# A change to a kernel

A Trainium2 kernel in raw Bass. Each change is traced through the code before it is run; then its result is given, and at the end why.

## The inputs

From the reference program:

~~~python
D_MODEL = 2048
BATCH = 1
SEQ = 256
DEPTH = 2
CHUNK = 64
EPS = 1e-6
N_BRANCH = 3
BRANCH_WIDTH = D_MODEL // 2
S5_WIDTH = BRANCH_WIDTH
S5_GROUP = 16
S5_GROUPS = S5_WIDTH // S5_GROUP
S5_STATE = 64
S5_BLOCK = 128
SSD_INNER = BRANCH_WIDTH
SSD_HEAD_DIM = 64
SSD_HEADS = SSD_INNER // SSD_HEAD_DIM
SSD_GROUPS = 2
SSD_STATE = 128
SSD_CONV = 4
SSD_CONV_DIM = SSD_INNER + 2 * SSD_GROUPS * SSD_STATE
ATT_HEAD_DIM = 64
ATT_HEADS = BRANCH_WIDTH // ATT_HEAD_DIM
ATT_KV_HEADS = 4
ATT_REP = ATT_HEADS // ATT_KV_HEADS
ATT_WIDTH = ATT_HEADS * ATT_HEAD_DIM
ATT_KV_WIDTH = ATT_KV_HEADS * ATT_HEAD_DIM
WINDOW = 128
WINDOW_CHUNKS = WINDOW // CHUNK
ROT_DIM = ATT_HEAD_DIM // 4
ROPE_THETA = 500000.0
IN_SIZES = (S5_WIDTH, S5_WIDTH, SSD_INNER, SSD_CONV_DIM, SSD_HEADS,
            ATT_WIDTH, ATT_KV_WIDTH, ATT_KV_WIDTH, ATT_WIDTH, N_BRANCH * D_MODEL)
D_IN = sum(IN_SIZES)
kernel_name = "hybrid_s5_ssd_swa_gated_trunk"
~~~

The reference program's inputs, by name, type and shape:

~~~text
x: float32 [1, 256, 2048]
norm_w: float32 [2, 2048]
w_in: float32 [2, 2048, 13328]
s5_a_re: float32 [2, 64, 64]
s5_a_im: float32 [2, 64, 64]
s5_b_re: float32 [2, 64, 64, 16]
s5_b_im: float32 [2, 64, 64, 16]
s5_c_re: float32 [2, 64, 16, 64]
s5_c_im: float32 [2, 64, 16, 64]
s5_d: float32 [2, 1024]
s5_log_dt: float32 [2, 64]
s5_w_glu: float32 [2, 1024, 1024]
s5_b_glu: float32 [2, 1024]
ssd_conv_w: float32 [2, 4, 1536]
ssd_conv_b: float32 [2, 1536]
ssd_dt_bias: float32 [2, 16]
ssd_a_log: float32 [2, 16]
ssd_d: float32 [2, 16]
ssd_norm_w: float32 [2, 1024]
att_q_norm: float32 [2, 64]
att_k_norm: float32 [2, 64]
att_sinks: float32 [2, 16]
w_branch: float32 [2, 3, 1024, 2048]
w_out: float32 [2, 2048, 2048]
~~~

## The kernel

This version passes the check below. Parts that the changes do not touch are left out, as marked.

~~~python
import math
from contextlib import ExitStack
import numpy as np
import concourse.bass as bass
from concourse import mybir
F32 = mybir.dt.float32
F32R = mybir.dt.float32r
ALU = mybir.AluOpType
ACT = mybir.ActivationFunctionType
AX = mybir.AxisListType
P = 128
D_MODEL, TOK, DEPTH = 2048, 256, 2
# ... lines 13 to 55 left out
def constants():
# ... lines 57 to 66 left out
    rot = np.zeros((P, P))
    half = HD // 8
    for h in (0, HD):
        for i in range(half):
            rot[h + half + i, h + i] = -1.0
            rot[h + i, h + half + i] = 1.0
    put("rot", rot)
# ... lines 74 to 82 left out
    cos, sin = np.ones((P, TOK)), np.zeros((P, TOK))
    for h in (0, HD):
        for i in range(half):
            for r in (h + i, h + half + i):
                cos[r], sin[r] = np.cos(ang[:, i]), np.sin(ang[:, i])
    put("cos", cos)
# ... lines 89 to 98 left out
    def mark(self, ins, name):
        self.seen.append(name)
        ins.then_inc(self.sem, 1)
        return ins
# ... lines 103 to 107 left out
def program(nc, x, norm_w, params, consts, bdense, stream, xs_out, order):
    with ExitStack() as ctx:
        def sem(name):
            return ctx.enter_context(nc.semaphore(name))
# ... lines 112 to 115 left out
        def sb(name, shape, dt=F32):
            n = 4
            for d in shape[1:]:
                n *= d
            o = top[0]
            top[0] += (n + 31) // 32 * 32
            return at(name, shape, dt, o)
# ... lines 123 to 134 left out
        kt = sb("kt", [P, 2, TOK])
# ... lines 136 to 141 left out
        s5p = sb("s5p", [P, 4, ST])
        pw = sb("pw", [P, LAG + 1, 2, ST])
        turn_hi = sb("turn_hi", [P, ST], F32R)
        dta = sb("dta", [P, 2, 2, 16])
# ... lines 146 to 151 stand in the diff
        prod2 = at("prod2", [P, 2, TOK], F32, o_proj + (SG + 4) * TOK * 4)
        state = at("state", [P, 2, 4, CH], F32, o_proj + (SG + 6) * TOK * 4)
        xc = sb("xc", [P, TOK])
# ... lines 155 to 162 left out
        qh = sb("qh", [P, TOK])
        rq = sb("rq", [P, TOK])
        rv = sb("rv", [P, TOK])
        tq = rq
# ... lines 167 to 177 left out
        bw = sb("bw", [P, 2, TOK])
# ... lines 179 to 199 left out
        kk = al("kk", [P, 4, 2 * TOK])
# ... lines 201 to 210 left out
        tg = al("tg", [P, 2, 2, TOK])
# ... lines 212 to 216 left out
        mm = ctx.enter_context(nc.psum_tensor("mm", [P, 2, 512], F32))
# ... lines 218 to 220 left out
        b5 = ctx.enter_context(nc.psum_tensor("b5", [P, 512], F32))
        b6 = ctx.enter_context(nc.psum_tensor("b6", [P, 512], F32))
# ... lines 223 to 234 left out
        pair_done = sem("pair_done")
# ... lines 236 to 271 left out
                s = Steps(sem({"P": "pe", "V": "vec", "A": "act", "G": "pool"}[e] + {"L": "_layer", "M": "_mix", "S": "_s5"}[kind]),
                          None if order is None else order[kind + e])
                steps[kind + e] = s
        LP, LV, LA, LG = (steps["L" + e] for e in "PVAG")
        MP, MV, MA, MG = (steps["M" + e] for e in "PVAG")
        SP, SV, SA, SGp = (steps["S" + e] for e in "PVAG")
        def C(name, w=None):
            a, n = CC[name]
            return cst[:, a:a + (w or n)]
        def PR(name, a=0, n=1):
            o = PP[name][0] + a
            return par[:, o:o + n]
# ... lines 284 to 298 left out
            def wait(self, s, name, back=0):
                self.e.wait_ge(s.sem, self.b[s] + (s.place(name) - back * s.n))
# ... lines 301 to 304 left out
        def _(e):
# ... lines 306 to 316 left out
            def load(nb, j):
                e.wait_ge(pair_done, nb + (j + 1 + SPLIT))
                e.dma_start(raw[:, j % RAW, :], stream[nb + (j + RAW)]).then_inc(landed[j % RAW], 16)
            with e.Fori(0, DEPTH) as L:
# ... lines 321 to 337 left out
                for j in range(N_IN):
                    load(nb, j)
                    if j == 8:
                        W.wait(LA, "lam_t")
# ... lines 342 to 415 left out
        def _(e):
# ... lines 417 to 432 left out
            def s5_tile(L, I, more, between):
# ... lines 434 to 447 left out
                W.wait(SA, "cos", 1)
# ... lines 449 to 500 left out
                W.wait(SP, "C", 1)
# ... lines 502 to 512 left out
            with e.Fori(0, DEPTH) as L:
# ... lines 514 to 531 left out
                W.wait(LP, "k_rot")
                W.settle()
                with e.Fori(0, 4) as I:
                    def parameters(c):
# ... lines 536 to 538 left out
                        W.wait(MA, "end", 2)
# ... lines 540 to 586 left out
                e.wait_ge(pair_done, e.snap(L * N_LAYER + N_BR + SPLIT))
# ... lines 588 to 592 left out
                W.wait(LP, "ss")
# ... lines 594 to 603 left out
        def _(e):
            W = Where(e)
            for s in (LA, MA, SA):
# ... lines 607 to 610 left out
            def hi(nb, j):
# ... lines 612 to 615 left out
                e.activation(w_hi[:, j % RAW, :], raw[:, j % RAW, :], ACT.Copy).then_inc(hi_done, 1)
# ... lines 617 to 621 left out
            def part(n, done, count, half=ta):
                e.wait_ge(pair_done, done)
                e.wait_ge(joined, count)
                W.settle()
                e.activation(half[:], mm[:, n % 2, 0:256], ACT.Copy).then_inc(lo_part, 1)
            def inv_sqrt(S_, name, out, logs, v, wait):
                wait()
                S_.mark(e.activation(logs, v, ACT.Ln), name + "_ln")
                W.wait(S_, name + "_ln")
                S_.mark(e.activation(out, logs, ACT.Exp, scale=-0.5), name + "_r")
            def split_x(L, q):
                e.wait_ge(x_w, L * 16 + (4 * q + 4))
                e.activation(h_hi[:, 4 * q:4 * q + 4, :], proj[:, 32 + 4 * q:36 + 4 * q, :], ACT.Copy).then_inc(x_hi, 1)
# ... lines 635 to 649 left out
            with e.Fori(0, DEPTH) as L:
                W.layer(L)
                nb = start(L, 0)
                for n in range(16):
                    hi(nb, n + LEAD)
                    if n == 0:
                        inv_sqrt(LA, "rs", rstd[:], sv[:, 1, :], sv[:, 0, :], lambda: W.wait(LV, "rs_v"))
                        e.wait_ge(par_in, e.snap((L + 1) * 16))
                        LA.mark(e.activation(sp[:, 0, :], PR("log_dt", 0, ST), ACT.Exp), "s5_dt")
                        LA.mark(e.activation(sd[:, 6, 0:16], PR("a_log", 0, 16), ACT.Exp), "exp_a")
                        LA.mark(e.activation(bgh[:], PR("b_glu", 0, BT), ACT.Copy, scale=0.5), "bgh")
                        W.wait(LV, "s5_ax")
                        LA.mark(e.activation(sp[:, 2, :], sp[:, 1, :], ACT.Tanh, scale=0.5), "s5_tanh")
                    if n == 1:
# ... lines 664 to 670 stand in the diff
                        W.wait(LP, "cs")
                        LA.mark(e.activation(csr[0:16, :], b7[0:16, 0:TOK], ACT.Copy), "cs_row")
                        LA.mark(e.activation(csb[:, 0:2, :], b7[:, TOK:TOK + 32].rearrange("p (a b) -> p a b", a=2), ACT.Copy, scale=-1.0), "cs_own")
                        LA.mark(e.activation(csb[:, 2, :], b7[:, TOK + 32:TOK + 48], ACT.Copy), "cs_rest")
# ... lines 675 to 682 stand in the diff
                        t = n - 5
                        W.wait(LV, f"bc_conv{t}_3")
                        if t >= 2:
                            W.wait(LV, f"bc_silu{t - 2}")
                        LA.mark(e.activation(bt[:, t % 2, :], kk[:, 2, 0:TOK] if t % 2 == 0 else kk[:, 2, TOK:], ACT.Tanh, scale=0.5), f"bc_tanh{t}")
                    if n == 9:
                        inv_sqrt(LA, "k", kk[:, 0, :], kk[:, 1, :], kk[:, 3, :], lambda: W.wait(LV, "k_v"))
                    if n == 15:
                        W.wait(LV, "k_fin")
                        e.dma_start(kscr.rearrange("a p t -> p a t"), kt[:]).then_inc(k_out, 16)
                        LA.mark(e.activation(small[:, 12:13], C("half_pi"), ACT.Copy), "prep_end")
                def sines():
                    W.wait(SGp, "frac")
                    W.wait(SV, "q2", 1)
                    SA.mark(e.activation(tab[:, 1, :], tB[:], ACT.Sin, scale=TWO_PI), "sin")
                    SA.mark(e.activation(tab[:, 0, :], tB[:], ACT.Abs), "abs")
                    W.wait(SA, "abs")
                    SA.mark(e.activation(tab[:, 0, :], tab[:, 0, :], ACT.Sin, scale=-TWO_PI, bias=C("half_pi")), "cos")
# ... lines 701 to 703 left out
                def gelu_tanh():
                    W.wait(SV, "g5b")
                    SA.mark(e.activation(t5[:], t5[:], ACT.Tanh, scale=GELU), "g5t")
                e.wait_ge(x_out, e.snap((L + 1) * 64))
                W.settle()
                with e.Fori(0, 4) as I:
# ... lines 710 to 712 left out
                    for s in range(8):
                        part(s, nb[0] + (s + 3), nj + s)
# ... lines 715 to 720 left out
                with e.Fori(0, 4) as I:
# ... lines 722 to 725 left out
                    def gate(g, tok):
                        if tok == 0:
                            e.wait_ge(gate_sum, gb + (g + 1))
                        else:
                            e.wait_ge(pair_done, nb[0] + (QUAD * g + QUAD + SPLIT))
                        e.wait_ge(spilled[tok], sb0 + 16 * g)
                        e.activation(gt[:, tok, :], mm[:, tok, :], ACT.Tanh, scale=rhalf[:, tok:tok + 1]).then_inc(gated, 1)
                    for c in range(2):
# ... lines 734 to 736 left out
                        def decay_exp():
                            W.wait(MV, "dd1")
                            MA.mark(e.activation(ex[:], ex[:], ACT.Exp), "ex")
                        def att_exp():
                            W.wait(MV, "es")
                            for h in range(2):
                                for b, (lo_c, hi_c) in enumerate(((0, 128), (128, 384))):
                                    q = 2 * b + h
                                    MA.mark(e.activation(pr[:, h, lo_c:hi_c], pr[:, h, lo_c:hi_c], ACT.Exp, bias=small[:, 4 + q:5 + q],
                                                         accum_out=small[:, 16 + q:17 + q]), f"pe{b}{h}")
                            MA.mark(e.activation(small[:, 20:24], small[:, 20:24], ACT.Exp), "pes")
                        def att_norm():
                            W.wait(MV, "rden")
                            for h in range(2):
                                for b, (lo_c, hi_c) in enumerate(((0, 128), (128, 384))):
                                    q = 28 + 2 * b + h
                                    MA.mark(e.activation(pr[:, h, lo_c:hi_c], pr[:, h, lo_c:hi_c], ACT.Copy, scale=small[:, q:q + 1]), f"pn{b}{h}")
                        def pt_out(h):
                            W.wait(MP, "A2")
                            MA.mark(e.activation(pt[:, h], (b5, b6)[h][:, 0:384], ACT.Copy), f"pt{h}")
                        for t in range(6):
                            s = 6 * c + t
                            if t == 0:
                                W.wait(MV, "qh", 1)
                                MA.mark(e.activation(tq[:], proj[:, bass.ds(i + Q, 1), :], ACT.Square), "q_sq")
                            if t == 4:
                                att_exp()
# ... lines 764 to 777 stand in the diff
                                W.wait(MV, "conv3")
                                W.wait(MP, "ys", 1)
                                MA.mark(e.activation(tt[:], xc[:], ACT.Tanh, scale=0.5), "xc_tanh")
# ... lines 781 to 784 left out
                            if t == 4:
                                MA.mark(e.activation(tz[:], proj[:, bass.ds(i + Z, 1), :], ACT.Tanh, scale=0.5), "tz")
                                MA.mark(e.activation(ta[:], proj[:, bass.ds(i + AG, 1), :], ACT.Tanh, scale=0.5), "ta")
                            if s == 11:
                                gelu_tanh()
                            if t == 5:
                                W.wait(MV, "yatt")
                                W.settle()
                                MA.mark(e.activation(ys[:, bass.ds(i + AG, 1), :], proj[:, bass.ds(i + Q, 1), :], ACT.Copy), "end")
# ... lines 794 to 802 left out
                def sg_tanh(j):
# ... lines 804 to 806 left out
                    LA.mark(e.activation(tsg[:, j % 2], proj[:, SG + 2 * j:SG + 2 * j + 2, :], ACT.Tanh, scale=0.5), f"sg_t{j}")
                def ssd_hi(q):
                    W.wait(LV, f"ssd_w{q}")
                    LA.mark(e.activation(ys[:, XS + 2 * q:XS + 2 * q + 2, :], proj[:, Z + 2 * q:Z + 2 * q + 2, :], ACT.Copy), f"ssd_hi{q}")
                def glu_hi(j):
                    W.wait(LV, f"glu_y{j}")
                    LA.mark(e.activation(ys[:, SG + 2 * j:SG + 2 * j + 2, :], proj[:, 2 * j:2 * j + 2, :], ACT.Copy), f"glu_hi{j}")
                nj = e.snap(L * N_JOIN + 33)
# ... lines 815 to 820 stand in the diff
                    if 1 <= n < 5:
                        q = n - 1
                        if q >= 2:
# ... lines 824 to 826 left out
                    if n == 5:
                        inv_sqrt(LA, "ssd", acc[:, 0, 0:TOK], nrm[:, 1, :], nrm[:, 0, :], lambda: W.wait(LV, "ssd_v"))
                    if n == 7:
                        sg_tanh(0)
# ... lines 831 to 844 stand in the diff
                            ssd_hi(2)
                            ssd_hi(3)
                        else:
                            glu_hi(j - 1)
                def merge_hi(B):
                    for half in range(2):
                        W.wait(LP, f"turn{B}{half}")
                        LA.mark(e.activation(h_hi[:, 4 * B + 2 * half:4 * B + 2 * half + 2, :],
                                             (b4, b5)[half][:].rearrange("p (m t) -> p m t", m=2), ACT.Copy, scale=0.5), f"mhi{B}{half}")
# ... lines 854 to 871 left out
                for j in range(4):
                    if j < 3:
                        hi(nb, j + LEAD)
                    else:
                        for q in range(3):
                            e.wait_ge(h_free, passed_by + (q + 1))
                            e.wait_ge(x_w, next_w + (4 * q + 4))
                            e.activation(h_hi[:, 4 * q:4 * q + 4, :], proj[:, 32 + 4 * q:36 + 4 * q, :], ACT.Copy).then_inc(x_hi, 1)
# ... lines 880 to 884 left out
                e.activation(h_hi[:, 12:16, :], proj[:, 44:48, :], ACT.Copy).then_inc(x_hi, 1)
                hi(nb, 3 + LEAD)
        @block.vector
        def _(e):
# ... lines 889 to 895 left out
                                ALU.subtract).then_inc(lo_done, 1)
            def tt_(out, a, b, op):
                return e.tensor_tensor(out, a, b, op)
# ... lines 899 to 909 stand in the diff
                W.wait(S, nm + "_n4")
            S_A = {LV: LA, MV: MA}
            def join(out, n, count, order=lambda a: a, half=ta):
                e.wait_ge(lo_part, count)
                W.settle()
                tt_(out, order(half[:]), order(mm[:, n % 2, 256:512]), ALU.add).then_inc(joined, 1)
# ... lines 916 to 941 left out
            with e.Fori(0, DEPTH) as L:
                W.layer(L)
                count = [0]
                def chain(ins, name=None):
                    name = name or f"c{count[0]}"
                    count[0] += 1
                    LV.mark(ins, name)
                    W.wait(LV, name)
                def S(k):
                    return sp[:, k, :]
                a_re, a_im = PR("a_re", 0, ST), PR("a_im", 0, ST)
# ... lines 953 to 1010 left out
                c_re = PR("c_re", 0, ST * 16).rearrange("p (j h) -> p j h", h=16)
                c_im = PR("c_im", 0, ST * 16).rearrange("p (j h) -> p j h", h=16)
# ... lines 1013 to 1016 left out
                def c_gamma(part):
                    if part == 0:
# ... lines 1019 to 1021 left out
                    else:
                        chain(tt_(cb, c_re, g_im, ALU.mult))
                        chain(tt_(c_re, c_im, g_re, ALU.mult))
                        chain(e.scalar_tensor_tensor(c_im, cb, -1.0, c_re, ALU.mult, ALU.subtract))
# ... lines 1026 to 1040 stand in the diff
                    chain(e.tensor_scalar(flat(dta[:, 1]), D(7), 0.5, None, ALU.mult))
                    chain(e.scalar_tensor_tensor(dta[:, 0], D(7).rearrange("p (a b) -> p a b", a=2), -1.0,
                                                 sd[:, 6, 0:16].unsqueeze(1).broadcast_to([P, 2, 16]), ALU.mult, ALU.mult), "dta")
                def conv(dst, src, wcol, S_, nm):
                    S_.mark(e.tensor_scalar(dst, src, wcol(3), wcol(4), ALU.mult, ALU.add), nm + "0")
                    for sft in range(1, 4):
                        W.wait(S_, nm + f"{sft - 1}")
                        S_.mark(e.scalar_tensor_tensor(dst[:, sft:TOK], src[:, 0:TOK - sft], wcol(3 - sft), dst[:, sft:TOK],
                                                       ALU.mult, ALU.add), nm + f"{sft}")
                def bc_dst(t):
                    return kk[:, 2, 0:TOK] if t % 2 == 0 else kk[:, 2, TOK:]
                ktf = flat(kt[:])
                def twice(a):
                    return a.unsqueeze(1).broadcast_to([P, 2, TOK])
# ... lines 1055 to 1058 left out
                def two(a):
                    return a.rearrange("p (a b) -> p a b", a=2)
                nb = e.snap(L * N_LAYER)
                for n in range(16):
# ... lines 1063 to 1065 left out
                    e.wait_ge(pair_done, nb + (n + 3))
                    if n == 0:
                        lo(nb, LEAD)
                        W.wait(LP, "ss")
                        LV.mark(e.tensor_scalar(sv[:, 0, :], b4[:, 0:TOK], 1.0 / D_MODEL, EPS, ALU.mult, ALU.add), "rs_v")
                        newton(LV, "rs", rstd[:], sv[:, 1, :], sv[:, 0, :])
                    bank = (by, bs)[n - 2][:, 0:TOK] if n in (2, 3) else mm[:, n % 2, 0:256]
                    if n < 4:
                        LV.mark(tt_(proj[:, BC + n, :], bank, rstd[:], ALU.mult), f"in{n}")
                    elif n < 6:
                        LV.mark(tt_(kt[:, n - 4, :], bank, rstd[:], ALU.mult), "k_raw" if n == 5 else "in4")
# ... lines 1077 to 1084 left out
                    if n == 5:
                        W.wait(LP, "dt_t")
                        for g in range(4):
                            rows = slice(32 * g, 32 * g + 16)
                            ins = tt_(sv[rows, 0, :], b6[rows, 0:256], rstd[rows, :], ALU.mult)
# ... lines 1090 to 1094 left out
                    if n == 4:
                        W.wait(LP, "rtok")
                        chain(e.tensor_copy(rtok[:], b5[:, 0:2]), "rtok")
                        chain(e.tensor_scalar(rhalf[:], rtok[:], 0.5, None, ALU.mult), "rhalf")
                    if n == 2:
                        s5_gamma()
# ... lines 1101 to 1107 stand in the diff
                                    f"dt_x{t}")
                        W.wait(LV, "dt_x1")
                        chain(e.scalar_tensor_tensor(D(1), D(0), -1.0, D(0), ALU.mult, ALU.max), "dt_abs")
                    if 6 <= n < 10:
                        t = n - 6
                        W.wait(LA, f"bc_tanh{t}")
                        LV.mark(e.scalar_tensor_tensor(proj[:, BC + t, :], bt[:, t % 2, :], 1.0, bc_dst(t), ALU.add, ALU.mult), f"bc_silu{t}")
                    if 4 <= n < 8:
                        t = n - 4
                        W.wait(LV, f"in{t}")
# ... lines 1118 to 1131 stand in the diff
                            b = (b4, b5)[g]
                            tri = C("tri", P)
# ... lines 1134 to 1146 stand in the diff
                def s5_halves(I, more):
                    v = b4[:].rearrange("p (a b) -> p a b", a=2)
                    w2, st2 = prod2[:], state[:].rearrange("p r j c -> p r (j c)")
                    def table(k):
                        return tab[:, k, :].unsqueeze(1).broadcast_to([P, 2, TOK])
                    def taps():
                        W.wait(SP, "KV")
                        W.wait(SP, "C", 1)
                        SV.mark(tt_(kb[:].rearrange("p t (g h) -> p t g h", g=8),
                                    bs[:, 256:256 + LAG * 16].rearrange("p (t h) -> p t h", t=LAG).unsqueeze(2).broadcast_to([P, LAG, 8, 16]),
                                    C("bmask").unsqueeze(1).unsqueeze(3).broadcast_to([P, LAG, 8, 16]), ALU.mult), "kb")
                    def back():
                        W.wait(SA, "cos")
# ... lines 1160 to 1172 left out
                    def forth():
                        W.wait(SV, "wim")
                        W.wait(SP, "C", 1)
# ... lines 1176 to 1182 left out
                    def out():
                        W.wait(SP, "C")
# ... lines 1185 to 1223 left out
                with e.Fori(0, 4) as I:
# ... lines 1225 to 1228 left out
                    for c in range(2):
# ... lines 1230 to 1243 left out
                        def st_make():
                            W.wait(MA, "ex")
                            MV.mark(tt_(ex[:], ex[:], gm[:, bass.ds(I // 2, 1), :].broadcast_to([P, 2, 384]), ALU.mult), "ST")
                        def att_scores():
# ... lines 1248 to 1258 left out
                            MV.mark(e.scalar_tensor_tensor(by_head(4), by_head(0), -1.0, nsink, ALU.mult, ALU.min), "nm")
                            W.wait(MV, "nm")
                            MV.mark(tt_(by_head(20), by_head(4), nsink, ALU.subtract), "es")
                        def att_sum():
                            W.wait(MA, "pes")
                            MV.mark(tt_(small[:, 24:28], small[:, 20:24], small[:, 16:20], ALU.add), "den")
                            W.wait(MV, "den")
                            W.wait(MA, "pn11", 1)
                            MV.mark(e.reciprocal(small[:, 28:32], small[:, 24:28]), "rden")
                        for t in range(6):
                            s = 6 * c + t
                            if t == 0:
# ... lines 1271 to 1275 left out
                                W.wait(MA, "xc_tanh")
                                MV.mark(e.scalar_tensor_tensor(xc[:], tt[:], 1.0, xc[:], ALU.add, ALU.mult), "xc")
                                decays()
                            if t == 1:
                                W.wait(MP, "q_rot")
                                MV.mark(e.tensor_scalar(rv[:], b7[:, 0:256], 1.0 / HD, EPS, ALU.mult, ALU.add), "q_v")
# ... lines 1282 to 1287 left out
                                W.wait(MV, "qh", 1)
# ... lines 1289 to 1318 left out
                            if t == 5:
                                W.wait(MA, "tz")
                                MV.mark(e.scalar_tensor_tensor(tz[:], tz[:], 1.0, slot(Z), ALU.add, ALU.mult), "zb")
                                W.wait(MA, "ta")
# ... lines 1323 to 1333 left out
                                W.wait(MA, "end")
# ... lines 1335 to 1350 left out
                for n in range(12):
# ... lines 1352 to 1354 left out
                    else:
# ... lines 1356 to 1362 left out
                        W.wait(LA, f"glu_t{2 * j + 1}")
# ... lines 1364 to 1367 left out
                    if n == 5:
# ... lines 1369 to 1371 left out
                        W.wait(LP, "ssd_ss3")
                        LV.mark(e.tensor_scalar(nrm[:, 0, :], b4[:, 0:256], 1.0 / BW, EPS, ALU.mult, ALU.add), "ssd_v")
                    if n == 6:
                        newton(LV, "ssd", acc[:, 0, 0:TOK], nrm[:, 1, :], nrm[:, 0, :])
                    if n in (6, 7):
                        for m in range(4 * n - 24, 4 * n - 20):
                            LV.mark(e.scalar_tensor_tensor(proj[:, Z + m, :], proj[:, Z + m, :], PR("ssd_norm", m), acc[:, 0, 0:TOK],
# ... lines 1379 to 1382 left out
                    if n >= 8:
                        LV.mark(e.scalar_tensor_tensor(tg[:, j % 2], tg[:, j % 2], 1.0, proj[:, 2 * j:2 * j + 2, :], ALU.add, ALU.mult), f"glu_a{j}")
                        W.wait(LV, f"glu_a{j}")
                        W.wait(LV, f"sg_b{j}")
                        LV.mark(e.scalar_tensor_tensor(proj[:, 2 * j:2 * j + 2, :], tg[:, j % 2], 0.125, proj[:, pairs, :],
                                                       ALU.mult, ALU.mult), f"glu_y{j}")
# ... lines 1389 to 1391 left out
                def branch(n, tok):
                    B, slot = n // 3, n % 3
                    if tok == 0:
                        e.wait_ge(branch_sum, e.snap(L * N_GROUP + (n + 1)))
                        e.wait_ge(gate_in[n % 2], e.snap((L * (N_GROUP // 2) + (n // 2 + 1)) * 16))
                    else:
                        e.wait_ge(pair_done, nb + (2 * n + 2 + SPLIT))
                    if slot == 0 and B:
                        W.wait(LP, f"turn{B - 1}1")
                    if slot == 2:
                        W.wait(LV, f"br_a{n - 1}{tok}")
                    LV.mark(e.scalar_tensor_tensor((tmp if slot else acc)[:, tok, :], gin[:, n % 2, tok, :], 1.0, mm[:, tok, :],
                                                   ALU.add, ALU.mult), f"br_p{n}{tok}")
                    if slot:
                        W.wait(LV, f"br_p{n}{tok}")
                        LV.mark(tt_(acc[:, tok, :], acc[:, tok, :], tmp[:, tok, :], ALU.add), f"br_a{n}{tok}")
                def merge_lo(B):
                    for half in range(2):
                        W.wait(LA, f"mhi{B}{half}")
                        to = slice(4 * B + 2 * half, 4 * B + 2 * half + 2)
                        LV.mark(e.scalar_tensor_tensor(h_lo[:, to, :], (b4, b5)[half][:].rearrange("p (m t) -> p m t", m=2), 0.5,
# ... lines 1413 to 1420 stand in the diff
                    lo(nb, 2 * n + 1 + LEAD)
                    if n % 3 == 2:
                        merge_lo(n // 3)
                W.settle()
                e.wait_ge(nw_pad, 1)
                with e.Fori(0, 3) as I:
                    nb = e.snap(L * N_LAYER + N_OUT + I * 4)
                    e.wait_ge(x_back, e.snap((L + 1) * 16))
                    for j in range(4):
                        e.wait_ge(pair_done, nb + (j + 3))
                        x_tile = flat(proj[:, bass.ds(I * 4 + j, 1), :])
                        tt_(x_tile, mm[:, j % 2, 0:256], flat(x_old[:, bass.ds(I * 4 + j, 1), :]), ALU.add).then_inc(x_part, 1)
                        e.wait_ge(x_part, e.snap(L * 16 + I * 4 + (j + 1)))
                        W.settle()
                        tt_(x_tile, x_tile, mm[:, j % 2, 256:512], ALU.add).then_inc(x_new, 1)
# ... lines 1436 to 1442 left out
                for j in range(4):
# ... lines 1444 to 1447 left out
                    e.wait_ge(pair_done, nb + (j + 3))
                    tt_(proj[:, 12 + j, :], mm[:, j % 2, 0:256], x_old[:, 12 + j, :], ALU.add).then_inc(x_part, 1)
                    e.wait_ge(x_part, made + (13 + j))
                    W.settle()
                    tt_(proj[:, 12 + j, :], proj[:, 12 + j, :], mm[:, j % 2, 256:512], ALU.add).then_inc(x_new, 1)
# ... lines 1453 to 1463 left out
        def _(e):
            W = Where(e)
            for s in (LP, MP, SP):
                e.sem_inc(s.sem, 2 * s.n)
            e.sem_inc(pair_done, SPLIT)
# ... lines 1469 to 1472 left out
            def pair(nb, j, before=None, after=None, out=None, both=True):
                e.wait_ge(lo_done, nb + (j + 1 + RAW))
                for k in range(KT):
# ... lines 1476 to 1478 left out
                    if not both:
                        ins = prod3(mm[:, j % 2, 0:256] if out is None else out, w_hi[:, j % RAW, w], w_lo[:, j % RAW, w], h_hi[:, k, :], h_lo[:, k, :],
                                    k == 0, k == KT - 1)
                        continue
                    e.matmul(mm[:, j % 2, :], w_hi[:, j % RAW, w], h_both[:, k].rearrange("p a t -> p (a t)"), start=k == 0, stop=False)
                    ins = e.matmul(mm[:, j % 2, 256:512], w_lo[:, j % RAW, w], h_hi[:, k, :], start=False, stop=k == KT - 1)
                    if after and k % 4 == 3 and k < KT - 1:
                        ins.then_inc(after, 1)
                ins.then_inc(pair_done, 1)
            def units(nb, j, sides, before=None):
                e.wait_ge(lo_done, nb + (j + 1 + RAW))
                for a in (1, 0) if before else (0, 1):
# ... lines 1491 to 1493 left out
                    for k in range(BT):
                        w = slice((a * BT + k) * P, (a * BT + k + 1) * P)
                        ins = prod3(mm[:, j % 2, a * 256:a * 256 + 256], w_hi[:, j % RAW, w], w_lo[:, j % RAW, w],
                                    xhi[:, k, :], xlo[:, k, :], k == 0, k == BT - 1)
                ins.then_inc(pair_done, 1)
            def block(nb, j, sides, first, last, free, done, before=None):
                e.wait_ge(lo_done, nb + (j + 1 + RAW))
                for tok in range(2):
# ... lines 1502 to 1504 left out
                    for k in range(QUAD):
# ... lines 1506 to 1509 left out
                        e.matmul(mm[:, tok, :], xhi[:, rows], w_lo[:, j % RAW, w], start=first and k == 0, stop=False)
                        e.matmul(mm[:, tok, :], xhi[:, rows], w_hi[:, j % RAW, w], start=False, stop=False)
                        ins = e.matmul(mm[:, tok, :], xlo[:, rows], w_hi[:, j % RAW, w], start=False, stop=last and k == QUAD - 1)
                    if last and tok == 0:
                        ins.then_inc(done, 1)
                ins.then_inc(pair_done, 1)
            with e.Fori(0, DEPTH) as L:
# ... lines 1517 to 1522 left out
                for n in range(16):
# ... lines 1524 to 1530 left out
                    if n in (6, 7):
# ... lines 1532 to 1537 left out
                        ins.then_inc(pair_done, 1)
                    else:
                        pair(nb, n, first if n == 0 else None, both=False, out=(by, bs)[n - 2][:, 0:TOK] if n in (2, 3) else None)
                    if n == 1:
                        e.wait_ge(const_in, 16)
                        e.wait_ge(x_sum, xs)
                        LP.mark(e.matmul(b4[:, 0:TOK], C("ones"), ssum[:], start=True, stop=True), "ss")
                    if n == 3:
                        W.wait(LV, "rs_n4")
                        for t in range(2):
                            ins = e.matmul(b5[:, t:t + 1], rstd[:, t * P:t * P + P], C("ident", 1), start=True, stop=True)
                        LP.mark(ins, "rtok")
                    if n == 4:
                        e.wait_ge(par_in, e.snap((L + 1) * 16))
                        W.settle()
                        for k4 in range(0, KT, 4):
                            for side in (h_lo, h_hi):
                                for g in range(4):
                                    k = k4 + g
# ... lines 1557 to 1569 stand in the diff
                            ins = e.transpose(b5[:, h * P:h * P + P], pw[:, 2 * h:2 * h + 2].rearrange("p t r s -> p (t r s)"), C("ident"))
# ... lines 1571 to 1577 stand in the diff
                        for b in range(2):
                            e.matmul(b7[0:16, b * P:b * P + P], dta[:, 0, b, :], C("tri", P), start=True, stop=True)
                        e.matmul(b7[:, TOK:TOK + 32], C("tri", P), dta[:, 0].rearrange("p a b -> p (a b)"), start=True, stop=True)
                        LP.mark(e.matmul(b7[:, TOK + 32:TOK + 48], C("strict"), dta[:, 0, 0, :], start=True, stop=True), "cs")
                    if n == 12:
                        W.wait(LV, "bc_silu3")
                        W.wait(LA, "lam_t")
                        for g in range(2):
# ... lines 1586 to 1594 stand in the diff
                    def kv():
                        e.wait_ge(s5_w, e.snap((L * 8 + i + 1) * 144))
                        e.wait_ge(s5_u, e.snap((L * 8 + i + 1) * 128))
                        W.wait(SGp, "bw3")
# ... lines 1599 to 1605 left out
                        for r in range(2):
                            for j in range(4):
                                for g in range(2):
                                    rows = slice(64 * g, 64 * g + 64)
                                    ins = e.matmul(b4[rows, r * 256 + j * CH:r * 256 + j * CH + CH], bw[rows, r, j * 64:j * 64 + 64],
                                                   ut[rows, j, :], start=True, stop=True)
                        SP.mark(ins, "KV")
                    def cs():
# ... lines 1614 to 1625 left out
                        SP.mark(ins, "C")
# ... lines 1627 to 1642 left out
                with e.Fori(0, 4) as I:
# ... lines 1644 to 1649 left out
                    for c in range(2):
# ... lines 1651 to 1659 left out
                        def a1():
                            W.wait(MV, "qh")
# ... lines 1662 to 1664 left out
                            for lo_c, hi_c, q in ((0, 128, 0), (128, 384, 1)):
                                for h in range(2):
                                    rows = slice(64 * h, 64 * h + 64)
                                    ins = e.matmul((b7, b6)[h][:, lo_c:hi_c], qh[rows, q * P:q * P + P], kcur[rows, 0:hi_c - lo_c], start=True, stop=True)
                            MP.mark(ins, "A1")
                        def a2():
                            W.wait(MA, "pn11")
# ... lines 1672 to 1675 left out
                        def a3():
                            W.wait(MA, "pt1")
# ... lines 1678 to 1695 left out
                        for t in range(6):
# ... lines 1697 to 1704 left out
                            if t == 1:
                                W.wait(MA, "q_sq")
# ... lines 1707 to 1711 left out
                                W.wait(MA, "pt1", 1)
# ... lines 1713 to 1719 left out
                for n in range(12):
# ... lines 1721 to 1726 left out
                    else:
# ... lines 1728 to 1731 left out
                        else:
                            W.wait(LA, f"glu_t{2 * n - 19}")
# ... lines 1734 to 1754 left out
                for n in range(N_GROUP):
                    hi_side, lo_side = sides[BRANCHES[n % 3]]
                    def free(tok):
                        if n:
                            W.wait(LV, f"br_p{n - 1}{tok}")
                        else:
                            W.wait(LA, f"glu_t{5 + 2 * tok}")
# ... lines 1762 to 1793 left out
        for k, s in steps.items():
            twice = 2 if k[0] in "MS" else 1
# ... lines 1796 to 1891 left out
~~~

## The check

Each version is built for the chip and then run in the instruction-level simulator with its race detector on. The run must end, and the outputs must be finite and agree with the reference within bounds. A version can fail by a data race, a semaphore race, a deadlock, NaN or inf, wrong values, a read of memory that it has not written, or a refusal by the build. The simulator fills memory that was never written with NaN and refuses most reads of bytes that still belong to an earlier tile. The race detector takes semaphore waits and drains, with what follows from them, as order. Queue order serves between TensorE's matmuls and transposes, except in the row-tile case below; on another engine it does not order a compute instruction's write after an earlier compute instruction's read, whatever the distance. It also counts as data races, when nothing orders them, two engines on one PSUM bank and 32-partition quadrant, reads included; two matmuls from different row tiles of one tiling mode into one bank and quadrant; and two Pool instructions in which different Q7 cores both read or both write the same 16 partitions, the cores being counted from each operand's start partition. A wait on an engine's compute instruction covers its earlier compute instructions. Most reads of SBUF or PSUM bytes last written under another tensor's name are refused, padding included.

## Change 1, to the kernel above

~~~diff
--- before.py
+++ after.py
@@ -146,6 +146,7 @@
         bgh = sb("bgh", [P, BT])
         csb = sb("csb", [P, 3, 16])
         rotw = sb("rotw", [P, P])
+        rotk = sb("rotk", [P, P])
         work = top[0]
         tab = at("tab", [P, 2, TOK], F32, o_proj + SG * TOK * 4)
         prod = at("prod", [P, 2, TOK], F32, o_proj + (SG + 2) * TOK * 4)
@@ -664,7 +665,9 @@
                         W.wait(LV, "turn_abs")
                         LA.mark(e.activation(sp[:, 5, :], sp[:, 3, :], ACT.Sin, scale=TWO_PI / 2), "s5_sin")
                         LA.mark(e.activation(sp[:, 6, :], sp[:, 4, :], ACT.Sin, scale=-TWO_PI / 2, bias=C("half_pi")), "s5_cos")
-                    if n == 7:
+                    if n == 8:
+                        W.wait(LP, "lam_T")
+                        LA.mark(e.activation(bw[:, 0, :], b5[:, 0:256], ACT.Copy), "lam_t")
                         W.wait(LV, "dt_abs")
                         LA.mark(e.activation(sd[:, 2, :], sd[:, 1, :], ACT.Exp, scale=-1.0), "dt_exp")
                     if n == 15:
@@ -675,8 +678,6 @@
                         W.wait(LA, "cs_row")
                         e.dma_start(cscr[:], csr[0:16, :]).then_inc(cs_out, 16)
                     if n == 6:
-                        W.wait(LP, "lam_T")
-                        LA.mark(e.activation(bw[:, 0, :], b5[:, 0:256], ACT.Copy), "lam_t")
                         W.wait(LV, "k_raw")
                         LA.mark(e.activation(kk[:, 0, :], kt[:].rearrange("p a b -> p (a b)"), ACT.Square), "k_sq")
                     if 5 <= n < 9:
@@ -764,14 +765,13 @@
                                 att_norm()
                             if s % QUAD == QUAD - 1:
                                 gate(s // QUAD, 0)
-                            if t == 1:
-                                inv_sqrt(MA, "q", qh[:], rq[:], rv[:], lambda: W.wait(MV, "q_v"))
                             if t == 5:
                                 pt_out(0)
                                 pt_out(1)
                             if s % QUAD == QUAD - 1:
                                 gate(s // QUAD, 1)
                             if t == 1:
+                                inv_sqrt(MA, "q", qh[:], rq[:], rv[:], lambda: W.wait(MV, "q_v"))
                                 decay_exp()
                             hi(nb, s + LEAD)
                             if t == 0:
@@ -815,6 +815,15 @@
                 for n in range(12):
                     if n < 8:
                         part(n, nb[0] + (n + 3), nj + n, t5)
+                    else:
+                        j = n - 8
+                        e.wait_ge(pair_done, nb[0] + (n + 3))
+                        if j >= 2:
+                            W.wait(LV, f"glu_y{j - 2}")
+                        for a in range(2):
+                            m = 2 * j + a
+                            LA.mark(e.activation(tg[:, j % 2, a, :], mm[:, n % 2, a * 256:a * 256 + 256], ACT.Tanh, scale=0.25,
+                                                 bias=bgh[:, m:m + 1]), f"glu_t{m}")
                     hi(nb, n + LEAD)
                     if n == 1:
                         LA.mark(e.activation(g2_hi[:], proj[:, 0:BT, :], ACT.Copy), "g2_hi")
@@ -831,14 +840,6 @@
                         ssd_hi(0)
                         ssd_hi(1)
                     if n >= 8:
-                        j = n - 8
-                        e.wait_ge(pair_done, nb[0] + (n + 3))
-                        if j >= 2:
-                            W.wait(LV, f"glu_y{j - 2}")
-                        for a in range(2):
-                            m = 2 * j + a
-                            LA.mark(e.activation(tg[:, j % 2, a, :], mm[:, n % 2, a * 256:a * 256 + 256], ACT.Tanh, scale=0.25,
-                                                 bias=bgh[:, m:m + 1]), f"glu_t{m}")
                         if j < 3:
                             sg_tanh(j + 1)
                         if j == 0:
@@ -899,11 +900,15 @@
             def flat(a):
                 return a.rearrange("p a b -> p (a b)")
             def newton(S, nm, y, t, v):
+                newton_product(S, nm, y, t, v)
+                newton_step(S, nm, y, t)
+            def newton_product(S, nm, y, t, v):
                 W.wait(S_A[S], nm + "_r")
                 S.mark(tt_(t, y, y, ALU.mult), nm + "_n1")
                 W.wait(S, nm + "_n1")
                 S.mark(tt_(t, t, v, ALU.mult), nm + "_n2")
                 W.wait(S, nm + "_n2")
+            def newton_step(S, nm, y, t):
                 S.mark(e.tensor_scalar(t, t, -0.5, 1.5, ALU.mult, ALU.add), nm + "_n3")
                 W.wait(S, nm + "_n3")
                 S.mark(tt_(y, y, t, ALU.mult), nm + "_n4")
@@ -1026,15 +1031,18 @@
                         chain(e.tensor_copy(c_re, ca), "gamma_end")
                 def D(k):
                     return sd[:, k, :]
-                def dt_softplus():
+                def dt_ratio():
                     W.wait(LA, "dt_exp")
                     chain(e.tensor_scalar(D(3), D(2), 2.0, None, ALU.add))
                     chain(e.reciprocal(D(4), D(3)))
                     chain(tt_(D(3), D(2), D(4), ALU.mult))
                     chain(tt_(D(4), D(3), D(3), ALU.mult))
-                    chain(e.tensor_scalar(D(5), D(4), 1.0 / 17, None, ALU.mult))
-                    for k in (15, 13, 11, 9, 7, 5, 3):
+                def dt_series(part):
+                    if part == 0:
+                        chain(e.tensor_scalar(D(5), D(4), 1.0 / 17, None, ALU.mult))
+                    for k in ((15, 13, 11, 9), (7, 5, 3))[part]:
                         chain(e.scalar_tensor_tensor(D(5), D(5), 1.0 / k, D(4), ALU.add, ALU.mult))
+                def dt_steps():
                     chain(e.scalar_tensor_tensor(D(5), D(5), 1.0, D(3), ALU.add, ALU.mult))
                     chain(e.tensor_scalar(D(1), D(0), 0.0, None, ALU.max))
                     chain(e.scalar_tensor_tensor(D(7), D(5), 2.0, D(1), ALU.mult, ALU.add))
@@ -1101,7 +1109,7 @@
                         s5_powers()
                     if n in (8, 9):
                         c_gamma(n - 8)
-                    if n == 6:
+                    if n == 7:
                         W.wait(LP, "dt")
                         for t in range(2):
                             LV.mark(tt_(sd[:, 0, t * 16:t * 16 + 16], b6[:, 256 + t * 16:272 + t * 16], PR("dt_bias", 0, 16), ALU.add),
@@ -1118,14 +1126,18 @@
                         if t >= 2:
                             W.wait(LV, f"bc_silu{t - 2}")
                         conv(bc_dst(t), proj[:, BC + t, :], lambda k, t=t: PR("conv", (8 + t) * 5 + k), LV, f"bc_conv{t}_")
+                    if n == 11:
+                        newton_step(LV, "k", kk[:, 0, :], kk[:, 1, :])
+                        dt_series(0)
                     if n == 12:
-                        dt_softplus()
+                        dt_series(1)
+                        dt_steps()
                     if n == 9:
                         W.wait(LP, "k_ss")
                         LV.mark(e.tensor_scalar(kk[:, 3, :], b7[:], 1.0 / HD, EPS, ALU.mult, ALU.add), "k_v")
                     if n == 10:
-                        newton(LV, "k", kk[:, 0, :], kk[:, 1, :], kk[:, 3, :])
-                        chain(e.scalar_tensor_tensor(kk[:, 1, :], ktf, PR("k_norm"), kk[:, 0, :], ALU.mult, ALU.mult), "kn")
+                        newton_product(LV, "k", kk[:, 0, :], kk[:, 1, :], kk[:, 3, :])
+                        dt_ratio()
                     if n == 13:
                         for g in range(2):
                             W.wait(LP, f"G{g}")
@@ -1134,13 +1146,17 @@
                             LV.mark(e.scalar_tensor_tensor(gm[:, g, 0:128], b[:, 0:128], 0.25, tri, ALU.mult, ALU.mult), f"gm{g}0")
                             LV.mark(e.tensor_scalar(gm[:, g, 128:256], b[:, 128:256], 0.25, None, ALU.mult), f"gm{g}1")
                             LV.mark(e.scalar_tensor_tensor(gm[:, g, 256:384], b[:, 256:384], 0.25, tri, ALU.mult, ALU.mult), f"gm{g}2")
+                    if n == 6:
+                        chain(e.tensor_scalar(rotk[:], C("rot"), PR("k_norm"), None, ALU.mult), "rotk")
                     if n == 11:
                         chain(e.tensor_scalar(rotw[:], C("rot"), PR("q_norm"), None, ALU.mult), "rotw")
-                    if n == 14:
-                        LV.mark(tt_(two(kk[:, 0, :]), two(kk[:, 1, :]), twice(C("cos")), ALU.mult), "k_c")
+                    if n == 13:
+                        chain(e.scalar_tensor_tensor(two(kk[:, 1, :]), two(ktf), PR("k_norm"), twice(C("cos")), ALU.mult, ALU.mult), "k_c")
                         W.wait(LP, "k_rot")
                         chain(tt_(two(kk[:, 3, :]), two(b6[:]), twice(C("sin")), ALU.mult))
-                        chain(tt_(ktf, kk[:, 0, :], kk[:, 3, :], ALU.add), "k_fin")
+                    if n == 14:
+                        chain(tt_(kk[:, 1, :], kk[:, 1, :], kk[:, 3, :], ALU.add))
+                        chain(tt_(ktf, kk[:, 1, :], kk[:, 0, :], ALU.mult), "k_fin")
                         chain(e.tensor_scalar(small[:, 9:10], C("half_pi"), 0.0, None, ALU.mult), "prep_end")
                 e.wait_ge(in_read, e.snap(L * 34 + 2))
                 W.settle()
@@ -1413,8 +1429,8 @@
                                                        h_hi[:, to, :].bitcast(F32), ALU.mult, ALU.subtract), f"mlo{B}{half}")
                 nb = e.snap(L * N_LAYER + N_BR)
                 for n in range(N_GROUP):
+                    branch(n, 0)
                     lo(nb, 2 * n + LEAD)
-                    branch(n, 0)
                     branch(n, 1)
                     if n == 0:
                         glu_lo(3)
@@ -1557,13 +1573,12 @@
                                     ins = e.matmul(b6[32 * g:32 * g + 16, 0:256], PR("w_dt", 16 * k, 16), side[:, k, :].bitcast(F32),
                                                    start=k4 == 0 and side is h_lo, stop=k4 == KT - 4 and side is h_hi)
                         LP.mark(ins, "dt_t")
-                    if n == 6:
+                    if n == 7:
                         W.wait(LV, "dt_s")
                         W.settle()
                         for t in range(2):
                             ins = e.matmul(b6[:, 256 + t * 16:272 + t * 16], sv[:, 0, t * P:t * P + P], C("pick"), start=True, stop=True)
                         LP.mark(ins, "dt")
-                    if n == 5:
                         W.wait(LV, "powers")
                         W.wait(LV, "rtok")
                         for h in range(2):
@@ -1571,7 +1586,9 @@
                         LP.mark(ins, "lam_T")
                     if n == 8:
                         W.wait(LA, "k_sq")
+                        W.wait(LV, "rotk")
                         LP.mark(e.matmul(b7[:], C("blk"), kk[:, 0, :], start=True, stop=True), "k_ss")
+                        LP.mark(e.matmul(b6[:], rotk[:], kt[:].rearrange("p a b -> p (a b)"), start=True, stop=True), "k_rot")
                     if n == 15:
                         W.wait(LV, "dta")
                         W.wait(LV, "k_v")
@@ -1586,9 +1603,6 @@
                             b = (b4, b5)[g]
                             e.matmul(b[:, 0:256], proj[:, BC + g, 0:P], proj[:, BC + 2 + g, :], start=True, stop=True)
                             LP.mark(e.matmul(b[:, 256:384], proj[:, BC + g, P:TOK], proj[:, BC + 2 + g, P:TOK], start=True, stop=True), f"G{g}")
-                    if n == 13:
-                        W.wait(LV, "kn")
-                        LP.mark(e.matmul(b6[:], C("rot"), kk[:, 1, :], start=True, stop=True), "k_rot")
                 def s5_products(I, more):
                     i = I + more
                     own = bd[:, 2 * TOK:3 * TOK].rearrange("p (r j h) -> p r j h", r=2, j=4)
~~~

### Trace

**Step 1. Hunks in order.**
- `rotk`, a new [P,128] F32 SBUF tensor (512 bytes per partition), sits before `work = top[0]`.
- ACT: `lam_t` (reads b5, writes bw) moves from n=6 to n=8, and `dt_exp` from n=7 to n=8.
- ACT mix: `inv_sqrt(MA, "q")` moves below both `gate` calls.
- ACT GLU: the `glu_t` block moves above `hi(nb, n + LEAD)`.
- Vector: `newton` is split into product and step, and `dt_softplus` into ratio, series and steps.
- Vector: the `dt_x` reads of b6 move from n=6 to n=7. `rotk` is made at n=6. The k newton runs at n=10 and 11; `kn` is gone; `k_c` is at n=13 and `k_fin` at n=14.
- Vector branch loop: `branch(n, 0)` comes before `lo(nb, 2 * n + LEAD)`.
- PE: `dt` (b6) moves from n=6 to n=7, and `lam_T` (b5) from n=5 to n=7. `k_rot` (b6, 512 columns) moves from n=13 to n=8.

**Step 2. rotk and the algebra.**
The old form was kn = kt·k_norm·r, then kn·cos + rotᵀ(kn)·sin. The new one is (kt·k_norm·cos + (k_norm·rot)ᵀkt·sin)·r. `rotk` scales rows of `rot` by a per-partition scalar, and the rows are the contraction index, so the product is right. `rot` stays inside one head: `rot[h + half + i, h + i]`. The factor r comes through `C("blk")`; if blk sums within a head, r is uniform there and commutes with the rotation. The body of blk is left out.

`rotk` is written in full by one `tensor_scalar` before PE reads it, and PE waits `W.wait(LV, "rotk")`. The matmul operands stay fp32 SBUF tensors, and b6 of 512 fp32 columns is exactly one bank.

**Step 3. kk slots.**
ACT writes Ln to kk1 and Exp to kk0. Vector n=10 puts y·y·v in kk1; n=11 applies the step and finishes kk0, ending with `W.wait(S, nm + "_n4")`. At n=13 `k_c` overwrites kk1, whose old value is consumed, then kk3 gets b6·sin. kk3 held v, last read by `_n2` at n=10, which was waited on. n=14 adds into kk1, chained, then `ktf` = kk1·kk0. PE's read of kt is covered by `W.wait(LP, "k_rot")` at n=13, and ACT's read of it by PE's wait on `k_sq`. kk2 belongs to the conv and is not touched. Values and order hold here.

**Step 4. dt chain.**
PE n=7 makes `dt`; Vector n=7 makes `dt_x` and `dt_abs`; ACT n=8 makes `dt_exp`; Vector n=10 begins `dt_ratio` with `W.wait(LA, "dt_exp")`. The series then runs 15, 13, 11, 9 at n=11 and 7, 5, 3 at n=12, the same coefficients in the same order. `dt_steps` follows in n=12. No cycle appears: ACT n=8 needs Vector n=7, and that needs PE n=7.

**Step 5. b6 through n=4 to n=8.**
PE n=4 writes `b6[32 * g:32 * g + 16, 0:256]` for each g as `dt_t`. Vector n=5 reads it into sv, and PE n=7 waits `dt_s` for that. PE n=7 then writes b6[:, 256:288] as `dt`. Vector n=7 runs `W.wait(LP, "dt")` and reads `b6[:, 256 + t * 16:272 + t * 16]` twice.

PE n=8 now issues `LP.mark(e.matmul(b6[:], rotk[:], ...), "k_rot")`, covering all 512 columns, those 32 included. What orders it after the two reads? The printed waits are `W.wait(LA, "k_sq")` and `W.wait(LV, "rotk")`.
- `k_sq` is ACT at n=6 and depends on `k_raw`, Vector n=5.
- `rotk` is Vector at n=6. A wait on it covers Vector instructions up to n=6, while `dt_x0` and `dt_x1` are issued at n=7, later than `rotk`.

Had `dt_x` stayed at n=6, it would precede `rotk` in Vector's code and the wait would cover it. Moving it to n=7 takes that away.

**Step 6. Does pair 8 give the order another way?**
`pair(nb, 8, ...)` waits lo_done for tile 8. Vector's `lo(nb, n + LEAD)` for n above 0 lies in left-out lines; n=0 calls `lo(nb, LEAD)`. With LEAD of 1, tile 8 is served in iteration 7; with 2 or more, in iteration 6 or earlier. If it stands in lines 1063 to 1065, it precedes the wait on pair n and so the `dt_x` reads, so either value leaves them uncovered.

mm bank 0 for pair 8 was last used by tile 4, so freeing it concerns iteration 4. ACT's wait on `dt_abs` stands at n=8, but PE n=8 waits only on ACT n=6. Lines 1524 to 1530 are left out and could hold another wait; none printed closes this.

The Trainium skill's page on PSUM says a TensorE write and a VectorE access on one bank and quadrant at once is a collision, whichever columns are touched. Here even the bytes overlap. A Vector that lags by one iteration lets PE overwrite `dt` before it is read.

**Step 7. Gpsimd's wait on k_rot.**
The pool block keeps `W.wait(LP, "k_rot")` ahead of its loop that defines `parameters(c)`. Before, `k_rot` followed the n=12 block, and therefore PE's `W.wait(LA, "lam_t")` and its n=9 to 12 work. Now it stands at n=8 and covers neither. Pool's later writes are mostly left out, so this weakening is noted without a verdict.

**Step 8. lam_T and lam_t.**
PE n=7 still waits `powers` and `rtok` before writing b5, and ACT n=8 waits `lam_T`. PE n=12 overwrites b5 after `W.wait(LA, "lam_t")`. The DMA side waits `lam_t` at j=8 after its own load; ACT's preceding `hi(nb, 8 + LEAD)` needs the load of index 8+LEAD−RAW, at most 8 if LEAD does not exceed RAW, which is already issued then. No cycle on that reading.

**Step 9. Remaining moves.**
If QUAD is 4, the `gate` calls at t=1 occur for s=7. Block 7 needs lo and hi of tile 7, issued at s=7−LEAD, not the q norm of that step, so no cycle is visible. `glu_t` before `hi(n + LEAD)` needs only pair n, and `glu_y{j - 2}` belongs to an earlier trip.

`branch(n, 0)` needs block 2n+1, whose lo must already be issued. With LEAD of 2 or more it is; with LEAD of 1, `lo(nb, 2 * n + 1)` would stand behind the wait and hang. LEAD is left out, but ACT's `part(n)` waits pair n before `hi(n + LEAD)`, which suggests lead above 1.

**Step 10. Weighing.**
The strongest finding is `k_rot` on b6 at PE n=8 against Vector's `dt_x` reads at n=7, with no printed order. A detector that works from waits should report it in the first layer. The branch-loop hang rests on an unseen constant and ranks below it. The forecast is a data race on b6.

Verdict before the run: it fails with a data race (chance of passing: 17 in 100).

### Result

The version failed with a data race.

~~~text
PsumBankConflict: PSUM bank conflict (core 0): DVE READ(b6) and the earlier PE WRITE(b6) both use PSUM bank 6, partitions 0-31, and nothing orders them: the earlier instruction is PE instruction #473 and engine DVE is only synchronized with PE instructions through #421.
Prior Instruction I-6195 :  PE Matmult out=[dt.float32@b6_set:[[512, 128], [1, 512]]] in=[dt.float32@kt_58_set:[[512, 128], [1, 512]], dt.float32@rotk_72_set:[[128, 128], [1, 128]]] start_tensor_calc=True stop_tensor_calc=True tile_size=(128, 128) tile_position=(0, 0)  update:S[pe_layer]++1
Current Instruction I-3671 : DVE TensorTensor wait:S[pe_layer]>=R[DVE_tmp_3668] out=[dt.float32@sd_110_set:[[256, 128], [1, 16]]] in=[dt.float32@b6_set+256:[[512, 128], [1, 16]], dt.float32@par_56_set+190:[[1518, 128], [1, 16]]] op=AluOpType.add  update:S[vec_layer]++1
~~~

## Trying a fix

Steps 5 and 6 found this: PE #473 is `k_rot`, the DVE read is `dt_x` at `b6_set+256`, synchronized only through #421. PE must wait for `dt_x1`, which also covers `rotk`. Step 7's weakened Pool wait gets `G1`, restoring the order through `lam_t`.

~~~diff
--- before.py
+++ after.py
@@ -531,5 +531,5 @@
                 W.wait(LV, "prep_end")
                 W.wait(LA, "cs_rest")
-                W.wait(LP, "k_rot")
+                W.wait(LP, "G1")
                 W.settle()
                 with e.Fori(0, 4) as I:
@@ -1587,5 +1587,5 @@
                     if n == 8:
                         W.wait(LA, "k_sq")
-                        W.wait(LV, "rotk")
+                        W.wait(LV, "dt_x1")
                         LP.mark(e.matmul(b7[:], C("blk"), kk[:, 0, :], start=True, stop=True), "k_ss")
                         LP.mark(e.matmul(b6[:], rotk[:], kt[:].rearrange("p a b -> p (a b)"), start=True, stop=True), "k_rot")
~~~

Both `dt_x` reads now precede `k_rot`. Vector reaches `dt_x1` after PE's `dt` at n=7 and needs nothing from PE's n=8, so no cycle appears. Pool's `G1` at n=12 lies before the old place of `k_rot`, which adds no later dependency than the passing kernel had. The main remaining risk is the branch loop, where `branch(n, 0)` before `lo` hangs if LEAD is 1; a pass is likely. Chance of passing: 80 in 100.

The patched version passed the check.

The run, in the simulator and not on a chip, confirms that the wait on `dt_x1` cures the race. It holds `k_ss` as well, which does not use b6; set between the two matmuls it would hold `k_rot` alone. The `G1` hunk restores and adds no order, although the try says that it restores some: its context prints Pool's `W.wait(LA, "cs_rest")`, and ACT makes `cs_rest` at n=15, after `lam_t` and after a wait on PE's `cs` of n=15, which follows `G1`. The forecast's "needs nothing from PE's n=8" leans on left-out lines.

## Why change 1 failed

Of its engine's own instructions a wait covers only those issued up to the marked instruction, so the wait must be, directly or through other waits, on the last reader or on something that follows it. In the older kernel `k_rot` waited for `kn`, made at Vector n=10, behind the n=6 reads. A chip would be exposed too: a late Vector could read `k_rot` output as `dt`, besides the collision that step 6 takes from the Trainium skill's PSUM page.

The trace in hindsight. Step 5 decided it and holds: the `rotk` wait of n=6 cannot cover reads issued at n=7.

Step 6 rested on left-out lines for `lo` and PE's n=8 prologue; the message shows that nothing there ordered the pair. Step 9 assumed that QUAD is 4, and its "suggests lead above 1" was a guess: `part` before `hi` would also run with LEAD of 1. Step 2 left `blk` open, and step 8 LEAD against RAW.

The patched version keeps the branch loop, the `gate` order and the algebra of the change, and in the simulator they raise no failure. Step 7 is right about what the moved `k_rot` covers by itself, but Pool's order was not weakened: the wait on `cs_rest`, left out of the listing, keeps it.

To carry over. When a matmul that overwrites a PSUM bank moves earlier, or another engine's reads of that bank move later, check that the matmul waits, directly or through other waits, on the last of those reads or on something that follows it. A wait on an instruction which that engine issues before them does not cover them.
